# A change to a kernel

A Trainium2 kernel in Tile. Each change is traced through the code before it is run; then its result is given, and at the end why.

## The inputs

From the reference program:

~~~python
D_MODEL = 2048
BATCH = 1
SEQ = 128
DEPTH = 2
DEC_BATCH = 1
DEC_SEQ = 128
PAST_LEN = 128
GRID_W = 64
HEAD_DIM = 128
MLA_HEADS = D_MODEL // (2 * HEAD_DIM)
MLA_Q_LORA = 3 * D_MODEL // 8
MLA_KV_LORA = D_MODEL // 4
MLA_NOPE_DIM = 128
MLA_ROPE_DIM = 64
MLA_V_DIM = 128
GQA_HEADS = D_MODEL // (2 * HEAD_DIM)
GQA_KV_HEADS = 2
DIFF_HEADS = D_MODEL // (2 * HEAD_DIM)
D_FF = ((8 * D_MODEL // 3 + 255) // 256) * 256
CONV_W = 3
ROPE_BASE = 10000.0
EPS = 1e-6
Q_BLOCK = 128
N_EVEN = (DEPTH + 1) // 2
N_ODD = DEPTH // 2
N_IN_AB = MLA_Q_LORA + MLA_KV_LORA + MLA_ROPE_DIM + (GQA_HEADS + 2 * GQA_KV_HEADS) * HEAD_DIM
N_IN_C = DIFF_HEADS * (2 * HEAD_DIM + 2 * HEAD_DIM + 2 * HEAD_DIM)
MLA_SCALE = (MLA_NOPE_DIM + MLA_ROPE_DIM) ** -0.5
HEAD_SCALE = HEAD_DIM ** -0.5
kernel_name = "hybrid_mla_gqa_diffattn_convffn_prefix_dit_step"
~~~

The reference program's inputs, by name, type and shape:

~~~text
x_prompt: float32 [1, 128, 2048]
x_sample: float32 [1, 128, 2048]
cache_mla_ckv: float32 [1, 1, 128, 512]
cache_mla_krope: float32 [1, 1, 128, 64]
cache_gqa_k: float32 [1, 1, 128, 2, 128]
cache_gqa_v: float32 [1, 1, 128, 2, 128]
cache_diff_k: float32 [1, 1, 128, 8, 2, 128]
cache_diff_v: float32 [1, 1, 128, 8, 256]
c: float32 [1, 2048]
c_ctx: float32 [2048]
w_ada: float32 [2, 2048, 12288]
b_ada: float32 [2, 12288]
g_norm_mix: float32 [2, 2048]
g_norm_ffn: float32 [2, 2048]
w_in_ab: float32 [1, 2048, 2880]
g_mla_q: float32 [1, 768]
w_mla_q_up: float32 [1, 768, 1536]
g_mla_kv: float32 [1, 512]
w_mla_kv_up: float32 [1, 512, 2048]
g_gqa_q: float32 [1, 128]
g_gqa_k: float32 [1, 128]
w_out_ab: float32 [1, 2048, 2048]
w_in_c: float32 [1, 2048, 6144]
lambda_q1: float32 [1, 128]
lambda_k1: float32 [1, 128]
lambda_q2: float32 [1, 128]
lambda_k2: float32 [1, 128]
g_diff_sub: float32 [1, 256]
w_out_c: float32 [1, 2048, 2048]
w_ffn_up: float32 [2, 2048, 11264]
w_ffn_conv: float32 [2, 3, 11264]
b_ffn_conv: float32 [2, 11264]
w_ffn_down: float32 [2, 5632, 2048]
g_final: float32 [2048]
~~~

## The kernel

This version passes the check below. Parts that the changes do not touch are left out, as marked.

~~~python
import math
from contextlib import ExitStack, contextmanager
import numpy as np
import concourse.bass as bass
import concourse.tile as tile
from concourse import mybir
from concourse._compat import with_exitstack
F32 = mybir.dt.float32
F32R = mybir.dt.float32r
BF16 = mybir.dt.bfloat16
AF = mybir.ActivationFunctionType
ALU = mybir.AluOpType
AX = mybir.AxisListType
PSUM = bass.MemoryType.PSUM
P = 128
D = 2048
KD = D // P
T = 128
NT = 2 * T
ROW = 2 * NT
SHIFT = 448
NL = 2
GRID_W = 64
EPS = 1e-6
MLA_SCALE = (128 + 64) ** -0.5
HEAD_SCALE = 128 ** -0.5
D_FF = 5632
NFF = D_FF // P
NQ = 2
KQ = NFF // NQ
TB = 16
LAMBDA_INIT = 0.8 - 0.6 * math.exp(-0.3 * 1)
_FIELDS = [
    ("ident", 128), ("ones", 128), ("inv", 5), ("mhalf", 16),
    ("rch", 128), ("rsh", 128), ("rcm", 128), ("rsm", 128),
    ("cond", 32), ("bada", NL * 6 * KD),
    ("gmix", NL * KD), ("gffn", NL * KD), ("gfin", 16),
# ... lines 38 to 40 left out
_AT = {}
# ... lines 42 to 45 left out
NCONST = _n
RATE = {"in": 0.5, "in3": 0.25, "heads": 0.85, "out0": 1.2, "c": 0.7, "outc": 0.7}
FRATE = {"up": 0.7, "down": 1.42}
PEW = {"heads": 1.0, "out0": 1.0, "c": 0.5}
QUIET = [4, 3, 3]
LATE = 3
FINE = 4
LAG = 2
AS_MADE = [(c, i - LAG * c) for i in range(KD + 2 * LAG) for c in (2, 1, 0) if 0 <= i - LAG * c < KD]
IN_TURN = ([(c, k) for k in range(12) for c in range(3)] + [(c, k) for c in range(3) for k in range(12, KD)])
LAST_LATE = ([(c, k) for c in range(3) for k in range(8)] + [(c, k) for c in range(3) for k in range(8, 14)]
             + [(c, k) for c in range(3) for k in range(14, KD)])
ROWS = [(0, j, q) for q in range(4) for j in (1, 0)]
# ... lines 59 to 63 left out
FEATS = [(0, 5, 1), (0, 5, 2), (0, 5, 3)]
# ... lines 65 to 67 left out
RLIMIT = {"ab": 20, "ffn0": 21, "c": 32, "ffn1": 33}
FLIMIT = {"ab": 0, "ffn0": 12, "c": 12, "ffn1": 15}
SUMMED = [22, 23, 24, 26, 27, 28, 30, 31]
INV = {2048: 0, 768: 1, 512: 2, 128: 3, 256: 4}
ENGINES = ["SP", "PE", "Activation", "DVE", "Pool"]
HOP = 120.0
BATCH = 600.0
PATIENCE = 2500.0
AHEAD = 450
REACH = 300
SLACK = 800.0
LEAD = 150
class Wall:
    engine = None
    def __init__(self, pools):
        self.pools, self.need, self.after, self.est = pools, None, [], 0.0
def AS_IS(i):
    return i
def size(ap):
    n = 1
    for s in ap.ap[1:]:
        n *= s[1]
    return n
# ... lines 91 to 100 left out
    at = b.offset % row
# ... lines 102 to 116 left out
class Op:
    def __init__(self, n, ins):
        self.n, self.ins = n, ins
        self.engine = str(ins.engine).split(".")[-1]
        self.after = []
# ... lines 122 to 128 left out
        self.bytes = 0
        if self.engine == "SP":
            o = ins.outs[0]
            self.bytes = 4 * size(o) * o.ap[0][1]
            self.cost = 330.0
        elif kind == "InstMatmult":
            mv = ins.ins[0]
            n = size(mv)
            self.main = mv.dtype == F32R
            self.late = 170.0
            if self.main:
                self.cost = n * 0.4427
                self.lo = ins.ins[1].bass_ap.tensor.name.startswith("wl")
            elif ins.outs[0].ap[0][1] == 32:
                self.cost = 0.43 * n
            else:
                self.cost = max((1 if ins.is_transpose else 2) * (n * 0.843 + 1), 110.0)
        elif self.engine == "DVE":
            if kind == "InstCustomDveAnt":
                self.cost, self.late, self.low = 138 + 1.042 * w, 160.0, True
            elif kind == "InstTensorScalarPtr" and two == 1 and w >= 128 and len(aps) <= 3:
                self.cost, self.late = 140 + 0.5 * w, 80.0
            else:
                self.cost, self.late = 80 + 1.045 * w, 80.0
            if aps[-1].ap[0][1] < 128:
                self.cost, self.late = self.cost + 95, 0.0
        elif self.engine == "Activation":
            self.cost, self.late = 160 + 0.84 * w, 40.0
            if kind == "InstActivation":
                self.cost += 60 + 140 * (len(ins.outs) > 1)
        else:
            self.cost = 1150.0 if kind == "InstTensorTensor" and w < 8 else 650 + 2.7 * w
class Order:
    def __init__(self, tc, nc):
        self.tc, self.nc = tc, nc
        self.home, self.turn = {}, {}
        self.gone, self.wall = {}, {}
    def tile(self, pl, ap, tag, bufs):
        name = ap.tensor.name
        key = (pl.id, tag)
        line = self.turn.setdefault(key, [])
        self.home[name] = (key, len(line), bufs or pl._bufs, pl.id, pl.space == PSUM)
        line.append(name)
    @contextmanager
    def pool(self, **kw):
        space = kw.get("space")
        with self.tc.tile_pool(**kw) as p:
            self.wall[p.id] = Wall(self.gone.get(space, ()))
            yield p
        self.gone[space] = self.gone.get(space, ()) + (p.id,)
    def settle(self):
        block = [i for i in self.nc.cur_bb.bb.instructions if type(i).__name__ != "BassTilePoolBoundary"]
        ops = [Op(n, i) for n, i in enumerate(block)]
        self.depend(ops)
        for line in self.place(ops).values():
            for a, b in zip(line, line[1:]):
                self.tie(b, a)
        for line in self.turn.values():
            firsts = [self.first[n] for n in line if n in self.first]
            for a, b in zip(firsts, firsts[1:]):
                if a.engine != b.engine:
                    self.tie(b, a)
    def tie(self, b, a):
        self.tc.add_manual_dep(b.ins, a.ins.name, mybir.DependencyInfo(
            mybir.DependencyClass.NoSync, mybir.DependencyReason.DATA), reason="order")
    def depend(self, ops):
        wrote, read, users = {}, {}, {}
        self.first = {}
        pool_users, walls = {}, []
        for op in ops:
            op.uses = []
            for aps, out in ((op.ins.ins, False), (op.ins.outs, True)):
                for a in aps:
                    b = getattr(a, "bass_ap", None)
                    if b is not None and b.tensor.name in self.home:
                        op.uses.append((b, out))
                        users.setdefault(b.tensor.name, {})[op] = True
                        pool_users.setdefault(self.home[b.tensor.name][3], {})[op] = True
        for op in ops:
            need = {}
            for b, out in op.uses:
                name = b.tensor.name
                m = 1 if self.home[name][4] else mask(b)
                for w, o in wrote.get(name, ()):
                    if w & m:
                        need[o] = True
                if m == 1 and not out:
                    for r, o in read.get(name, ()):
                        if o.engine == op.engine:
                            need.setdefault(o, False)
                if out:
                    for r, o in read.get(name, ()):
                        if r & m:
                            need[o] = True
                    wrote[name] = [(w, o) for w, o in wrote.get(name, ()) if w & ~m] + [(m, op)]
                    read[name] = [(r, o) for r, o in read.get(name, ()) if r & ~m]
                else:
                    read.setdefault(name, []).append((m, op))
                if name in self.first:
                    need.setdefault(self.first[name], False)
                else:
                    self.first[name] = op
                    key, n, bufs, pid, _ = self.home[name]
                    line = self.turn[key]
                    if n and line[n - 1] in self.first:
                        need.setdefault(self.first[line[n - 1]], False)
                    if n >= bufs:
                        for o in users.get(line[n - bufs], ()):
                            need.setdefault(o, True)
                    elif pid in self.wall:
                        wall = self.wall[pid]
                        if wall.need is None:
                            wall.need = {o: False for q in wall.pools for o in pool_users.get(q, ())}
                            walls.append(wall)
                        need[wall] = False
            need.pop(op, None)
            op.need = need
        for op in walls + ops:
            for o in op.need:
                o.after.append(op)
        self.walls = walls
    def place(self, ops):
        lines = {}
        ready = {}
        for op in self.walls + ops:
            op.left = len(op.need)
        done_walls = [w for w in self.walls if not w.left]
        def release(o, x):
            o.est = max(o.est, x)
            o.left -= 1
            if not o.left:
                if isinstance(o, Wall):
                    for k in o.after:
                        release(k, o.est)
                else:
                    ready.setdefault(o.engine, []).append(o)
                    dirty.add(o.engine)
        dirty = set(ENGINES)
        for op in ops:
            if not op.left:
                ready.setdefault(op.engine, []).append(op)
                op.est = 0.0
        engines = ENGINES
        for w in done_walls:
            for k in w.after:
                release(k, 0.0)
        mains = [o for o in ops if o.main]
        front = 0
        free = {e: 0.0 for e in engines}
        best = {e: None for e in engines}
        mode = ["r"]
        end_dma = [0.0]
        def choose(e):
            c = ready.get(e)
            if c and e != "PE":
                limit = mains[front].n + (AHEAD if e == "SP" else REACH) if front < len(mains) else 1 << 30
                c = [o for o in c if o.n <= limit]
            if not c:
                return None
            t = free[e]
            now = [o for o in c if o.est <= t + 30]
            if e == "PE":
                big = [o for o in now if o.main]
                sides = [o for o in now if not o.main]
                if big:
                    nxt = min(big, key=lambda o: o.n)
                    ripe = [o for o in sides if o.est + (0 if mode[0] == "f" else SLACK) <= t and o.n < nxt.n + LEAD]
                    if ripe and (mode[0] == "f" or nxt.lo and (sum(o.cost for o in ripe) >= BATCH
                                                               or t - min(o.est for o in ripe) >= PATIENCE)):
                        return t, min(ripe, key=lambda o: o.n)
                    return t, nxt
                if sides:
                    return t, min(sides, key=lambda o: o.n)
            elif now:
                o = min(now, key=lambda o: o.n)
                if o.low:
                    soon = [k for k in c if not k.low and k.est < t + o.cost * 0.5 and k.n < o.n + 400]
                    if soon:
                        o = min(soon, key=lambda k: k.est)
                        return o.est, o
                return t, o
# ... lines 310 to 312 left out
        while left:
# ... lines 314 to 332 left out
            free[e] = t + cost
            op.set = True
            dirty.add(e)
            if op.main:
# ... lines 337 to 339 left out
            for o in op.after:
                data = o.need[op] and not (e == "PE" and o.engine == "PE")
                release(o, (done + (35 if o.engine == e else HOP)) if data else t)
        return lines
@with_exitstack
def step_kernel(ctx: ExitStack, tc: tile.TileContext, A: dict):
# ... lines 346 to 348 left out
    keep = ctx.enter_context(tc.tile_pool(name="keep", bufs=1))
    wpool = ctx.enter_context(tc.tile_pool(name="wpool", bufs=3))
    tmp = ctx.enter_context(tc.tile_pool(name="tmp", bufs=2))
    small = ctx.enter_context(tc.tile_pool(name="small", bufs=4))
    pacc = ctx.enter_context(tc.tile_pool(name="pacc", bufs=3, space=PSUM))
    pmisc = ctx.enter_context(tc.tile_pool(name="pmisc", bufs=1, space=PSUM))
    ppool = {}
    def banks(name):
        return order.pool(name=name, bufs=1, space=PSUM)
    uid = [0]
    def nm(s):
        uid[0] += 1
        return f"{s}_{uid[0]}"
    def T_(pl, shape, tag, dt=F32, bufs=None):
        kw = {} if bufs is None else {"bufs": bufs}
        ap = pl.tile(shape, dt, tag=tag, name=nm(tag), **kw)
        order.tile(pl, ap, tag, bufs)
        return ap
# ... lines 367 to 369 left out
    def C(name):
        a, w = _AT[name]
        return cst[:, a:a + w]
    ident, ones = C("ident"), C("ones")
    def inv(n):
        a = _AT["inv"][0] + INV[n]
        return cst[:, a:a + 1]
# ... lines 377 to 383 left out
    def load_cw(l):
        ada["cw"] = T_(keep, [P, 4, 2 * NFF], "convw")
        (sp.dma_start(out=ada["cw"], in_=A["wconv"][:, l]))
    chains = []
    def step():
        for g in list(chains):
            if next(g, chains) is chains:
                chains.remove(g)
    def start(g):
        if next(g, chains) is not chains:
            chains.append(g)
    def flush():
        while chains:
            step()
    def stat_init():
        return {"acc": None, "n": 0, "last": None}
    def stat_add(st, src, n):
        st["n"] += 1
        if st["n"] == 1:
            st["acc"] = T_(keep, [P, NT], "sqacc")
            act.activation(st["acc"], src, AF.Square)
            return
        sq = T_(tmp, [P, NT], "sq", bufs=2)
        act.activation(sq, src, AF.Square)
        if st["n"] == n:
            st["last"] = sq
        else:
            pool.tensor_tensor(out=st["acc"], in0=st["acc"], in1=sq, op=ALU.add)
    def rstd(cols, n, factor=1.0, out=None):
        v = T_(small, [P, 2], "rv")
        at = 0
        for ps in cols:
            w = n // len(cols)
            dve.tensor_scalar(out=v[:, at:at + w], in0=ps, scalar1=EPS, scalar2=factor ** -2,
                              op0=ALU.add, op1=ALU.mult)
            at += w
        r = T_(small, [P, 2], "rr") if out is None else out
        pool.tensor_tensor(out=r[:, :n], in0=v[:, :n], in1=C("mhalf")[:, :n], op=ALU.pow)
        return r
    def bank():
        return T_(pmisc, [P, 512], "misc")
    def att_bank():
        return T_(ppool["att"], [P, 512], "att", bufs=3)
    def stat_rstd(st, width, bank=bank, **kw):
        ps = bank()
        for g in range(2):
            t = slice(g * T, (g + 1) * T)
            pe.matmul(ps[:, g:g + 1], st["acc"][:, t], inv(width), start=True, stop=False)
            pe.matmul(ps[:, g:g + 1], st["last"][:, t], inv(width), start=False, stop=True)
        return rstd([ps[:, 0:2]], 2, **kw)
    def diagonal(r, cols):
        dg = T_(tmp, [P, 2 * T], "diag", bufs=1)
        for i, c in enumerate(cols):
            dve.tensor_scalar(out=dg[:, i * T:(i + 1) * T], in0=ident, scalar1=r[:, c:c + 1],
                              scalar2=None, op0=ALU.mult)
        return dg
    def spread(dg, cols=(0, 1), bank=bank):
        ps = bank()
        n = len(cols) * T
        pe.matmul(ps[:, :n], ones, dg[:, :n], start=True, stop=True)
        return ps[:, :n]
    def split(out_hi, out_lo, src, pin=lambda i: i):
        pin(act.copy(out_hi, src))
        pin(dve.tensor_tensor(out=out_lo, in0=src, in1=out_hi.bitcast(F32), op=ALU.subtract))
    fine = [False]
    class Weights:
        def __init__(self, src, nblk, per_tile, cycle=0):
            self.src, self.nblk, self.per = src, nblk, per_tile
            self.cycle = cycle
            self.at, self.blocks = 0, []
            self.half = None
        def load(self):
            raw = T_(wpool, [P, 4, 512], "raw").rearrange("p g n -> p (g n)")
            sp.dma_start(out=raw, in_=self.src[self.at])
            self.at += 1
            return raw
        def ahead(self, pin):
            if not self.half:
                self.half = [self.load(), 0]
            raw, lo = self.half
            self.blocks += self.halves(raw, lo, pin)
            self.half = None if lo else [raw, 8]
        def halves(self, raw, lo, pin=lambda i: i):
            wh = T_(wpool, [P, 1024], "wh", F32R, bufs=4)
            wl = T_(wpool, [P, 1024], "wl", F32R, bufs=4)
            split(wh, wl, raw[:, lo * P:(lo + 8) * P], pin)
            return [(wh[:, b * P:(b + 1) * P], wl[:, b * P:(b + 1) * P]) for b in range(8)]
# ... lines 471 to 500 left out
        ps = [T_(pacc, [P, 512], "acc") for _ in range(3)]
# ... lines 502 to 517 left out
        ps = T_(pacc, [P, 512], "acc")
# ... lines 519 to 534 left out
    def load_half(j, h, tag):
        raws = [T_(wpool, [P, 4, 512], tag, **({"bufs": 2} if tag == "araw" else {})) for _ in range(2)]
        for t, raw in enumerate(raws):
            sp.dma_start(out=raw, in_=A["w_ada"][0, j, 0, 2 * h + t])
        return [raw.rearrange("p g n -> p (g n)").rearrange("p (b n) -> p b n", b=8) for raw in raws]
    def half_unit(j, h, raws, pin=lambda i: i):
        ps = T_(ppool["ada"], [P, 512], "ada", bufs=1)
        for k in range(KD):
            g = k % 4
            pin(pe.matmul(ps[32 * g:32 * g + 32, :NT], condw[:, k, :], raws[k // 8][:, k % 8],
                          start=(k < 4), stop=(k >= KD - 4), skip_group_check=True))
        am = T_(tmp, [P, 512], "am", bufs=1)
        act.copy(am[:, :NT], ps[:, :NT])
        pt = T_(ppool["ada"], [P, 512], "ada", bufs=1)
        for b in range(2):
            pe.transpose(pt[:, b * P:(b + 1) * P], am[:, b * P:(b + 1) * P], ident)
        at = slice(2 * h, 2 * h + 2)
# ... lines 552 to 555 left out
        if j == 1:
            dve.scalar_tensor_tensor(out=scl[:, 0, 0, at], in0=out, scalar=1.0,
                                     in1=vector("gmix", 0, 0, 0)[:, at], op0=ALU.add, op1=ALU.mult)
        if h == 1:
            done.add((0, j, 0))
    def vector(name, l, j, q):
        at = (l * _AT[name][1] // NL) + j * KD + 4 * q
        return C(name)[:, at:at + 4, None].to_broadcast([P, 4, 2])
    def ada_finish(l, j, q):
        got = dict(ada)
        def copy():
            am = T_(tmp, [P, 512], "am", bufs=1)
            act.copy(am, got["ps"])
            got["am"] = am
        def turn(pin=None):
            pt = bank() if pin else T_(ppool["ada"], [P, 512], "ada", bufs=1)
            pin = pin or (lambda i: i)
            for b in range(4):
                pin(pe.transpose(pt[:, b * P:(b + 1) * P], got["am"][:, b * P:(b + 1) * P], ident))
            out = mod[:, l, j, 4 * q:4 * q + 4]
            dve.tensor_reduce(out=out, in_=pt.rearrange("p (b g r) -> p b r g", b=4, g=4)[:, :, 0:2],
                              axis=AX.X, op=ALU.add)
            biased(l, j, q)
        return [copy, turn]
    def biased(l, j, q):
        out = mod[:, l, j, 4 * q:4 * q + 4]
        dve.tensor_tensor(out=out, in0=out, in1=vector("bada", l, j, q), op=ALU.add)
        scales(l, j, q, out)
    def scales(l, j, q, out):
        if j in (1, 4):
            dve.scalar_tensor_tensor(out=scl[:, l, j // 4, 4 * q:4 * q + 4], in0=out, scalar=1.0,
                                     in1=vector("gmix" if j == 1 else "gffn", l, 0, q),
                                     op0=ALU.add, op1=ALU.mult)
        done.add((l, j, q))
    def load_row():
        sp.dma_start(out=condb, in_=A["condb"])
        for r in range(2):
            (act.activation(condb[:, r], condb[:, r], AF.Silu))
    def feature_sum(unit, t, c, raw, junk):
        l, j, q = unit
        (dve.tensor_tensor_reduce(
            out=junk, in0=raw, in1=condb[:, c].rearrange("p (g n) -> p g n", g=4), scale=1.0, scalar=0.0,
            op0=ALU.mult, op1=ALU.add, accum_out=mod[:, l, j, 4 * q + t, c:c + 1]))
    def feature_step():
        l, j, q = FEATS[feat["i"]]
# ... lines 601 to 611 left out
    def sum_rows(t, raw, ps=None):
        if t == 0:
            ada["ps"] = ps or T_(ppool["ada"], [P, 512], "ada", bufs=1)
        for g in range(4):
            i = pe.matmul(ada["ps"][32 * g:32 * g + 32, :], condw[:, 4 * t + g, :], raw[:, g],
                          start=(t == 0), stop=(t == 3), skip_group_check=True)
            if pinned[0]:
                (i)
# ... lines 620 to 633 left out
        raw = ada["raw"]
# ... lines 635 to 653 left out
    def pump(rows, feats=0.0, until=None):
        until = until or RLIMIT[stage[0]]
        step()
        ada["due"] += rows
        while ada["due"] >= 0.25:
            if ada["i"] >= until and not later:
                ada["due"] = 0.0
                break
            dve_or_none = ada["i"] >= until or ada["i"] in SUMMED
            ada["due"] -= 0.25 if dve_or_none else 0.25 * ada["pew"]
            row_step(until)
        feat["due"] += feats
        while feat["due"] >= 1.0 and feat["i"] < FLIMIT[stage[0]]:
            feat["due"] -= 1.0
            feature_step()
    def ensure(l, j, qs=range(4)):
        for u in [(l, j, q) for q in qs]:
            while u in ROWS and ada["i"] <= ROWS.index(u):
                row_step()
            while u in FEATS and u not in done:
                feature_step()
            while u not in done:
                later.pop(0)()
    def norm_scale(st):
        return spread(diagonal(stat_rstd(st, D), (0, 1)))
    def modulate(hx, rb, l, which, chunks, fixed=False):
        pin = AS_IS if fixed else lambda i: i
        lows = []
        def low(c, h):
            eng = dve if (c % 4 == 0 if fixed else c % 2 == 0) else pool
            pin(eng.tensor_tensor(out=hx[:, c, NT:2 * NT], in0=h, in1=hx[:, c, :NT].bitcast(F32),
                                  op=ALU.subtract))
        for c in chunks:
            h = T_(tmp, [P, NT], "nt", bufs=4)
            pin(dve.tensor_tensor(out=h, in0=x[:, c], in1=rb, op=ALU.mult))
            for g in range(2):
                s = slice(g * T, (g + 1) * T)
                a_ = scl[:, l, which, c, g:g + 1]
                b_ = mod[:, l, 3 * which, c, g:g + 1]
                if g == 0:
                    pin(dve.tensor_scalar(out=h[:, s], in0=h[:, s], scalar1=a_, scalar2=b_,
                                          op0=ALU.mult, op1=ALU.add))
                else:
                    pin(act.activation(h[:, s], h[:, s], AF.Identity, scale=a_, bias=b_))
            pin(act.copy(hx[:, c, :NT], h))
            lows.append((c, h))
            if not fixed or len(lows) > 1:
# ... lines 701 to 710 left out
        def load_tile(t):
            raw = tile_(t)
            sp.dma_start(out=raw, in_=A["w_ada"][u[0], u[1], u[2], t])
            return raw
# ... lines 715 to 724 left out
        def last_rows():
            sum_rows(3, raws[3])
            rest[0]()
        def turn():
            rest[1](AS_IS)
        ps = first_three(W, lambda k: hx[:, k, :NT], lambda k: hx[:, k, NT:2 * NT],
                         AS_MADE if fixed else IN_TURN, lambda: sum_rows(2, raws[2]), fixed)
# ... lines 732 to 734 left out
    def residual(ps, l, which, c, st=None):
        for g in range(2):
            s = slice(g * T, (g + 1) * T)
            dve.scalar_tensor_tensor(out=x[:, c, s], in0=ps[:, s],
                                     scalar=mod[:, l, 3 * which + 2, c, g:g + 1],
                                     in1=x[:, c, s], op0=ALU.mult, op1=ALU.add)
        if st is not None:
            stat_add(st, x[:, c], KD)
    def rope(dst, src, heads, half, cn, sn):
        cb = C(cn)[:, None, :].to_broadcast([P, heads, T])
        sn_ = C(sn)
        t = T_(tmp, [P, 2, T], "rope", bufs=1)
        for a in range(0, P, 2 * half):
            lo, hi = slice(a, a + half), slice(a + half, a + 2 * half)
            for to, of in ((hi, lo), (lo, hi)):
                dve.tensor_tensor(out=t[to, :heads], in0=src[of],
                                  in1=sn_[of, None, :].to_broadcast([half, heads, T]), op=ALU.mult)
        dve.tensor_tensor(out=dst, in0=src, in1=cb, op=ALU.mult)
        dve.tensor_tensor(out=dst, in0=dst, in1=t[:, :heads], op=ALU.add)
    def softmax_parts(s, mx, sums, rs, const, p):
        nmx = T_(small, [P, 2], "nmx")
        dve.tensor_reduce(out=mx[:, 0:1], in_=s[:, 0:T], axis=AX.X, op=ALU.max)
        dve.tensor_reduce(out=mx[:, 1:2], in_=s[:, T:3 * T], axis=AX.X, op=ALU.max)
        if rs is None:
            dve.tensor_scalar(out=nmx, in0=mx, scalar1=-const, scalar2=None, op0=ALU.mult)
        else:
            dve.scalar_tensor_tensor(out=nmx, in0=mx, scalar=-1.0, in1=rs, op0=ALU.mult, op1=ALU.mult)
        for g, c in ((0, slice(0, T)), (1, slice(T, 3 * T))):
            act.activation(p[:, c], s[:, c], AF.Exp, bias=nmx[:, g:g + 1],
                           scale=const if rs is None else rs[:, g:g + 1],
                           accum_out=sums[:, g:g + 1])
    def transposed(pl, p):
        pt = T_(ppool["att"], [P, 512], "att", bufs=3)
        for b in range(3):
            pe.transpose(pt[:, b * T:(b + 1) * T], p[:, b * T:(b + 1) * T], ident)
        o = T_(pl, [P, 3 * T], "pT", bufs=2)
        act.copy(o, pt[:, :3 * T])
        return o
    def head_ab(pl, pairs, rs, v, hx, c):
        s = T_(ppool["att"], [P, 512], "att", bufs=3)
        for g, ks in ((0, slice(0, T)), (1, slice(T, 3 * T))):
            for i, (q, k) in enumerate(pairs):
                pe.matmul(s[:, ks], q[:, g * T:(g + 1) * T], k[:, ks],
                          start=(i == 0), stop=(i == len(pairs) - 1))
        mx = T_(small, [P, 2], "mx")
# ... lines 780 to 783 left out
        dve.reciprocal(out=rec, in_=sums)
        dve.tensor_scalar(out=p[:, :T], in0=p[:, :T], scalar1=rec[:, 0:1], scalar2=None, op0=ALU.mult)
        dve.tensor_scalar(out=p[:, T:], in0=p[:, T:], scalar1=rec[:, 1:2], scalar2=None, op0=ALU.mult)
        yield
        pT = transposed(pl, p)
        yield
        o = T_(ppool["att"], [P, 512], "att", bufs=3)
        pe.matmul(o[:, 0:T], v(0), pT[:, 0:T], start=True, stop=True)
        pe.matmul(o[:, T:NT], v(1), pT[:, T:2 * T], start=True, stop=False)
        pe.matmul(o[:, T:NT], v(2), pT[:, 2 * T:], start=False, stop=True)
        split(hx[:, c, :NT], hx[:, c, NT:2 * NT], o[:, :NT])
    def mixer_ab(hx, rb0, st):
        l = 0
        with order.pool(name="ab", bufs=1) as ab:
            with order.pool(name="abp", bufs=1) as pj:
                T_(ab, [P, SHIFT // 4], "pad")
                kv_in = T_(ab, [P, 4, 2, 3 * T], "kv_in", F32R)
                ckc = T_(pj, [P, 4, T], "ckc")
                kr = T_(ab, [P, 3 * T], "kr")
                kg = T_(ab, [P, 2, 3 * T], "kg")
                vg = T_(ab, [P, 3, 2, P], "vg")
                def caches():
                    (sp.dma_start(out=ckc, in_=A["cache_ckv"]))
                    split(kv_in[:, :, 0, T:2 * T], kv_in[:, :, 1, T:2 * T], ckc)
                    (sp.dma_start(out=kr[:, T:2 * T], in_=A["cache_krope"]))
                    (sp.dma_start(out=kg[:, :, T:2 * T], in_=A["cache_gqa_k"]))
                    (sp.dma_start(out=vg[:, 1], in_=A["cache_gqa_v"]))
# ... lines 811 to 813 left out
                rsm = T_(ab, [P, 2], "rsmla")
                pr = T_(pj, [P, 15, NT], "proj")
                ck, kb, vb = pr[:, 6:10], pr[:, 11:13], pr[:, 13:15]
                sq, sk = stat_init(), stat_init()
                def queries(c):
                    stat_add(sq, pr[:, c], 6)
                    t = T_(tmp, [P, NT], "nt", bufs=4)
                    act.activation(t, pr[:, c], AF.Identity, scale=C("gmq")[:, c:c + 1])
                    act.copy(ql[:, c, :NT], t)
                    dve.tensor_tensor(out=ql[:, c, NT:], in0=t, in1=ql[:, c, :NT].bitcast(F32),
                                      op=ALU.subtract)
                    if c == 5:
                        yield
                        yield
                        stat_rstd(sq, 768, factor=MLA_SCALE, out=rsm)
                def latents(c):
                    stat_add(sk, ck[:, c], 4)
                    if c == 3:
# ... lines 832 to 838 left out
                        for i in range(4):
                            dve.scalar_tensor_tensor(out=ck[:, i], in0=ck[:, i],
                                                     scalar=C("gmkv")[:, i:i + 1],
                                                     in1=rb, op0=ALU.mult, op1=ALU.mult)
                            for g, to in ((0, slice(0, T)), (1, slice(2 * T, 3 * T))):
                                split(kv_in[:, i, 0, to], kv_in[:, i, 1, to],
                                      ck[:, i, g * T:(g + 1) * T])
                        sp.dma_start(out=A["o_ckv"], in_=ck[:, :, 0:T])
                def key_rope():
                    act.copy(kr[:, 0:T], pr[:, 10, 0:T])
                    sp.dma_start(out=A["o_krope"], in_=kr[0:64, 0:T])
                    rope(kr[:, None, 2 * T:], pr[:, 10:11, T:], 1, 32, "rcm", "rsm")
                    yield
                def keys(c):
# ... lines 853 to 856 left out
                    for g in range(2):
                        pe.matmul(pst[:, g:g + 1], s2[:, g * T:(g + 1) * T], inv(128),
                                  start=True, stop=True)
                    r = rstd([pst[:, 0:2]], 2)
                    yield
                    dg = diagonal(r, (0, 1))
                    yield
                    dve.scalar_tensor_tensor(out=kb[:, c], in0=kb[:, c], scalar=C("gkn"),
                                             in1=spread(dg), op0=ALU.mult, op1=ALU.mult)
                    act.copy(kg[:, c, 0:T], kb[:, c, 0:T])
                    rope(kg[:, c:c + 1, 2 * T:], kb[:, c:c + 1, T:], 1, 64, "rch", "rsh")
                    if c == 1:
                        sp.dma_start(out=A["o_gqa_k"], in_=kb[:, :, 0:T])
                def values(c):
                    pt = T_(ppool["att"], [P, 512], "att", bufs=3)
                    for g in range(2):
                        pe.transpose(pt[:, g * T:(g + 1) * T], vb[:, c, g * T:(g + 1) * T], ident)
                    act.copy(vg[:, 0, c], pt[:, 0:T])
                    act.copy(vg[:, 2, c], pt[:, T:NT])
                    if c == 1:
                        sp.dma_start(out=A["o_gqa_v"], in_=vg[:, 0])
                    yield
# ... lines 879 to 891 left out
                def part(W, k0, n, first, rate, between=None, **kw):
                    for c in range(23):
                        ps = gemm(W.chunk(), lambda k: hx[:, k0 + k, :NT], lambda k: hx[:, k0 + k, NT:2 * NT])
                        to = pr[:, c] if c < 15 else qb[:, c - 15]
                        if first:
                            act.copy(to, ps)
                        else:
                            dve.tensor_tensor(out=to, in0=to, in1=ps, op=ALU.add)
                        if between:
                            between(c)
                        pump(rate, **kw)
                second = {}
                def second_half(c):
                    if c == 2:
                        second[1] = load_half(1, 1, "araw")
                    elif c == 8:
                        half_unit(1, 1, second[1])
                        second[0] = load_half(0, 1, "araw")
                    elif c == 15:
                        half_unit(0, 1, second[0])
                    elif c > 15:
                        pump(2 * RATE["in"], until=4)
                for h in range(2):
                    modulate(hx, rb0, 0, 0, range(2 * h, 2 * h + 2))
                    W = Weights(A["w_in_ab"][3 * h:3 * h + 3], 2, 8, cycle=23)
                    if h == 0:
                        part(W, 0, 2, True, 0, second_half)
                    else:
                        part(W, 2, 2, False, 2 * RATE["in"], until=4)
                W = Weights(A["w_in_ab"][6:], 4, 4, cycle=23)
# ... lines 922 to 932 left out
            with order.pool(name="abh", bufs=1) as hp:
# ... lines 934 to 936 left out
                WQ = Weights(A["w_q_up"], 6, 2)
                WK = Weights(A["w_kv_up"], 4, 4)
# ... lines 939 to 941 left out
                def gqa_query(h):
                    s2 = T_(tmp, [P, NT], "sq", bufs=2)
                    act.activation(s2, qb[:, h], AF.Square)
                    act.activation(qb[:, h], qb[:, h], AF.Identity, scale=C("gqn"))
                    yield
                    pst = T_(pmisc, [P, 512], "misc")
                    for g in range(2):
                        pe.matmul(pst[:, g:g + 1], s2[:, g * T:(g + 1) * T], inv(128),
                                  start=True, stop=True)
                    rstd([pst[:, 0:2]], 2, HEAD_SCALE, rsb[:, h])
                    rope(qb[:, h:h + 1, T:], qb[:, h:h + 1, T:], 1, 64, "rch", "rsh")
                def gqa(h):
                    k = kg[:, h // 4]
                    return head_ab(hp, [(qb[:, h], k)], rsb[:, h], lambda b: vg[:, b, h // 4], o, 8 + h)
                def mla(h, qnh, qrh, knh, vh):
                    half = slice(64 * (h % 2), 64 * (h % 2) + 64)
                    return head_ab(hp, [(qnh, knh), (qrh[half], kr[half])], rsm,
                                   lambda b: vh[:, b], o, h)
                flush()
                start(gqa_query(0))
                for h in range(8):
                    if h % 2 == 0:
                        for i in range(2):
                            ps = gemm(WQ.chunk(), qh, qlo)
                            qn[h + i] = T_(hp, [P, NT], "qn", bufs=4)
                            act.copy(qn[h + i], ps)
                            pump(RATE["heads"])
                        ps = gemm(WQ.chunk(), qh, qlo)
                        ev = T_(tmp, [P, NT], "nt", bufs=4)
                        act.copy(ev, ps)
                        qr = T_(hp, [P, NT], "qr", bufs=2)
                        act.copy(qr[:, 0:T], ev[:, 0:T])
                        rope(qr[:, None, T:], ev[:, None, T:], 1, 32, "rcm", "rsm")
                        pump(RATE["heads"])
                    if h < 7:
                        start(gqa_query(h + 1))
                    start(gqa(h))
                    ps = gemm(WK.chunk(), kh, klo, 3 * T)
                    kn = T_(hp, [P, 3 * T], "kn", bufs=2)
                    act.copy(kn, ps)
                    pump(RATE["heads"])
                    ps = gemm(WK.chunk(), kh, klo, 3 * T)
                    vt = T_(hp, [P, 3 * T], "vt", bufs=2)
                    act.copy(vt, ps)
                    pump(RATE["heads"])
                    def values_and_head(h, vt, *a):
                        pt = T_(ppool["att"], [P, 512], "att", bufs=3)
                        for b in range(3):
                            pe.transpose(pt[:, b * T:(b + 1) * T], vt[:, b * T:(b + 1) * T], ident)
                        vm = T_(hp, [P, 3, P], "vm", bufs=2)
                        act.copy(vm.rearrange("p b d -> p (b d)"), pt[:, :3 * T])
                        yield
                        yield from mla(h, *a, vm)
                    start(values_and_head(h, vt, qn[h], qr, kn))
                flush()
        ensure(l, 2)
        ada["pew"] = PEW["out0"]
        W = Weights(A["w_out_ab"], KD, 1)
        oh, ol = (lambda k: o[:, k, :NT]), (lambda k: o[:, k, NT:2 * NT])
        for c in range(KD):
            fine[0] = c >= KD - QUIET[1]
            residual(gemm(W.chunk(), oh, ol, first=8), l, 0, c, st)
            pump(RATE["out0"] if c < KD - QUIET[1] else 0)
    def mixer_c(cp, hx, W, ready, todo, st):
        l = 1
        lm = T_(cp, [P, 2], "lm")
        la = C("lam")
        dve.tensor_tensor(out=lm, in0=la[:, 0:2], in1=la[:, 2:4], op=ALU.mult)
        ps = att_bank()
        (pe.matmul(ps[:, 0:2], ones, lm, start=True, stop=True))
        ex = T_(cp, [P, 2], "ex")
        act.activation(ex, ps[:, 0:2], AF.Exp)
        nlam = T_(cp, [P, 1], "nlam")
        dve.scalar_tensor_tensor(out=nlam, in0=ex[:, 1:2], scalar=-LAMBDA_INIT, in1=ex[:, 0:1],
                                 op0=ALU.add, op1=ALU.subtract)
        xh, xl = (lambda k: hx[:, k, :NT]), (lambda k: hx[:, k, NT:2 * NT])
        product = lambda: ready.pop(0) if ready else gemm(W.chunk(), xh, xl, between=todo.pop(0) if todo else None)
        T_(cp, [P, SHIFT // 4 - 24], "pad")
        o_all = T_(cp, [P, KD, ROW], "oall", F32R)
        def project(h):
            q = T_(cp, [P, 2, NT], "dq", bufs=2)
            k = T_(cp, [P, 2, 3 * T], "dk", bufs=2)
            v = T_(cp, [P, 3, 2 * P], "dv", bufs=2)
            sp.dma_start(out=k[:, :, T:2 * T], in_=A["cache_diff_k"][:, 2 * h:2 * h + 2])
            sp.dma_start(out=v[:, 1], in_=A["cache_diff_v"][:, h])
            quiet = h == 0
            fine[0] = False
            summed = h == 7 and ada["i"] in SUMMED and ada["t"] == 0
            rate = 0 if quiet or summed else RATE["c"]
            for dst, to in ((q, T), (k, 2 * T)):
                for i in range(2):
                    ev = T_(cp, [P, NT], "dev", bufs=2)
                    act.copy(ev, product())
                    act.copy(dst[:, i, 0:T], ev[:, 0:T])
                    rope(dst[:, i:i + 1, to:], ev[:, None, T:], 1, 64, "rch", "rsh")
                    pump(rate)
            sp.dma_start(out=A["o_diff_k"][:, 2 * h:2 * h + 2], in_=k[:, :, 0:T])
            pt = T_(ppool["att"], [P, 512], "att", bufs=3)
            for i in range(2):
                ev = T_(cp, [P, NT], "dev", bufs=2)
                act.copy(ev, product())
                pump(rate)
                for g in range(2):
                    pe.transpose(pt[:, g * NT + i * P:g * NT + (i + 1) * P],
                                 ev[:, g * T:(g + 1) * T], ident)
            act.copy(v[:, 0], pt[:, 0:NT])
            act.copy(v[:, 2], pt[:, NT:])
            sp.dma_start(out=A["o_diff_v"][:, h], in_=v[:, 0])
            return q, k, v
        def attend(h, q, k, v):
            mx = T_(small, [P, 2, 2], "dmx")
            sums = T_(small, [P, 2, 2], "dsums")
            pj = []
            for j in range(2):
                s = T_(ppool["att"], [P, 512], "att", bufs=3)
                for g, ks in ((0, slice(0, T)), (1, slice(T, 3 * T))):
                    pe.matmul(s[:, ks], q[:, j, g * T:(g + 1) * T], k[:, j, ks],
                              start=True, stop=True)
                p = T_(cp, [P, 3 * T], f"p{j}", bufs=1)
                softmax_parts(s, mx[:, j], sums[:, j], None, HEAD_SCALE, p)
                pj.append(p)
            rec = T_(small, [P, 2, 2], "drec")
            dve.reciprocal(out=rec, in_=sums)
            nl = T_(small, [P, 2], "nl")
            dve.tensor_scalar(out=nl, in0=rec[:, 1], scalar1=nlam, scalar2=None, op0=ALU.mult)
            for g, ks in ((0, slice(0, T)), (1, slice(T, 3 * T))):
                dve.tensor_scalar(out=pj[1][:, ks], in0=pj[1][:, ks], scalar1=nl[:, g:g + 1],
                                  scalar2=None, op0=ALU.mult)
                dve.scalar_tensor_tensor(out=pj[0][:, ks], in0=pj[0][:, ks],
                                         scalar=rec[:, 0, g:g + 1], in1=pj[1][:, ks],
                                         op0=ALU.mult, op1=ALU.add)
            yield
            pT = transposed(cp, pj[0])
            yield
            o = T_(ppool["att"], [P, 512], "att", bufs=3)
            pe.matmul(o[:, 0:NT], pT[:, 0:T], v[:, 0], start=True, stop=True)
            pe.matmul(o[:, NT:], pT[:, T:2 * T], v[:, 1], start=True, stop=False)
            pe.matmul(o[:, NT:], pT[:, 2 * T:], v[:, 2], start=False, stop=True)
            ss = T_(small, [P, 2], "ss")
            on = T_(cp, [P, 2, NT], "on", bufs=1)
            for g in range(2):
                act.activation(on[:, g], o[:, g * NT:(g + 1) * NT], AF.Square,
                               accum_out=ss[:, g:g + 1])
            var = T_(small, [P, 2], "var")
            k2 = (1.0 - LAMBDA_INIT) ** -2
            dve.tensor_scalar(out=var, in0=ss, scalar1=k2 / 256, scalar2=k2 * EPS,
                              op0=ALU.mult, op1=ALU.add)
            pool.tensor_tensor(out=var, in0=var, in1=C("mhalf")[:, 0:2], op=ALU.pow)
            for g in range(2):
                dve.scalar_tensor_tensor(out=on[:, g], in0=o[:, g * NT:(g + 1) * NT],
                                         scalar=var[:, g:g + 1], in1=C("gsub"),
                                         op0=ALU.mult, op1=ALU.mult)
            yield
            pt = T_(ppool["att"], [P, 512], "att", bufs=3)
            for i in range(2):
                for g in range(2):
                    pe.transpose(pt[:, i * NT + g * T:i * NT + (g + 1) * T],
                                 on[:, g, i * P:(i + 1) * P], ident)
            src = pt.rearrange("p (i t) -> p i t", i=2)
            split(o_all[:, 2 * h:2 * h + 2, :NT], o_all[:, 2 * h:2 * h + 2, NT:2 * NT], src)
        for h in range(8):
            start(attend(h, *project(h)))
        flush()
        ensure(l, 2)
        W = Weights(A["w_out_c"], KD, 1)
        oh, ol = (lambda k: o_all[:, k, :NT]), (lambda k: o_all[:, k, NT:2 * NT])
        ready = first_three(W, oh, ol, LAST_LATE)
        for c in range(KD):
            fine[0] = c >= KD - QUIET[2]
            residual(ready.pop(0) if ready else gemm(W.chunk(), oh, ol), l, 0, c, st)
            pump(RATE["outc"] if c < KD - QUIET[2] else 0)
        ensure(l, 4)
        ensure(l, 3)
        while later:
            later.pop(0)()
    def ffn(hx, W, ready, todo, l, st):
        xh, xl = (lambda k: hx[:, k, :NT]), (lambda k: hx[:, k, NT:2 * NT])
        product = lambda: ready.pop(0) if ready else gemm(W.chunk(), xh, xl, between=todo.pop(0) if todo else None)
        WD = Weights(A["w_down"][l], KQ, TB)
        cw = ada["cw"]
        with order.pool(name=f"ffn{l}", bufs=1) as fp, banks(f"pffn{l}") as pf:
            feat["pool"] = pf
            feat["due"] = 0.0
            T_(fp, [P, SHIFT // 4], "pad")
            def conv(m):
                early = l > 0 and bool(ready)
                pin = AS_IS if early else lambda i: i
                ps = product()
                y = T_(fp, [P, NT], "cv", bufs=3)
                pin(act.activation(y, ps, AF.Identity, scale=cw[:, 1, m:m + 1], bias=cw[:, 3, m:m + 1]))
                y3 = y.rearrange("p (g t) -> p g t", g=2)
                p3 = ps.rearrange("p (g t) -> p g t", g=2)
                pin(dve.scalar_tensor_tensor(out=y3[:, :, 1:], in0=p3[:, :, :T - 1],
                                             scalar=cw[:, 0, m:m + 1], in1=y3[:, :, 1:],
                                             op0=ALU.mult, op1=ALU.add))
                pin(dve.scalar_tensor_tensor(out=y3[:, :, :T - 1], in0=p3[:, :, 1:],
                                             scalar=cw[:, 2, m:m + 1], in1=y3[:, :, :T - 1],
                                             op0=ALU.mult, op1=ALU.add))
                if early:
                    W.ahead(pin)
                return y
            def up(q):
                gs = []
                for i in range(q * KQ, (q + 1) * KQ):
                    rate = 0 if i < LATE else FRATE["up"]
                    fine[0] = False
                    gate = conv(i)
                    pump(0, rate)
                    val = conv(NFF + i)
                    pump(0, rate)
                    act.activation(gate, gate, AF.Silu)
                    dve.tensor_tensor(out=val, in0=gate, in1=val, op=ALU.mult)
                    g = T_(fp, [P, ROW], "g", F32R, bufs=KQ)
                    split(g[:, :NT], g[:, NT:2 * NT], val)
                    gs.append(g)
                    if l == 0 and i == LATE - 1:
                        load_row()
                return gs
            def down(gs, q):
                for c in range(KD):
                    quiet = q == NQ - 1 and c >= KD - QUIET[0]
                    fine[0] = quiet
                    ps = gemm(WD.chunk(), lambda k: gs[k][:, :NT], lambda k: gs[k][:, NT:2 * NT])
                    residual(ps, l, 1, c, st if q == NQ - 1 else None)
                    pump(0, 0 if quiet else FRATE["down"])
# ... lines 1167 to 1173 left out
    with banks("pab") as ppool["ada"]:
# ... lines 1175 to 1178 left out
        ps = [bank(), att_bank()]
# ... lines 1180 to 1190 left out
        W = Weights(A["w_up"][0], KD, 1)
# ... lines 1192 to 1196 left out
    with order.pool(name="cc", bufs=1) as cp, banks("pc") as ppool["ada"]:
        ada["pool"] = cp
        ppool["att"] = ppool["ada"]
        W = Weights(A["w_in_c"], KD, 1)
        hx, ready, todo = modulated(st, 1, 0, W, True)
        load_cw(1)
        st = stat_init()
        ada["pew"] = PEW["c"]
        mixer_c(cp, hx, W, ready, todo, st)
        W = Weights(A["w_up"][1], KD, 1)
        hx, ready, todo = modulated(st, 1, 1, W, True)
    stage[0] = "ffn1"
    st = stat_init()
    ffn(hx, W, ready, todo, 1, st)
    rb = norm_scale(st)
    for c in range(KD):
        dve.scalar_tensor_tensor(out=x[:, c], in0=x[:, c], scalar=C("gfin")[:, c:c + 1], in1=rb,
                                 op0=ALU.mult, op1=ALU.mult)
        if c % 4 == 3:
            sp.dma_start(out=A["o_y"][:, c - 3:c + 1], in_=x[:, c - 3:c + 1])
    order.settle()
def _rope_tables(rot_dim):
    n_rows = T // GRID_W
    row = np.repeat(np.arange(n_rows), GRID_W).astype(np.float32)
    col = np.tile(np.arange(GRID_W), n_rows).astype(np.float32)
    n_freq = rot_dim // 4
    freqs = np.float32(10000.0) ** (-np.arange(n_freq, dtype=np.float32) / np.float32(n_freq))
    ang = np.concatenate([row[:, None] * freqs, col[:, None] * freqs], axis=-1).astype(np.float32)
    c, s = np.cos(ang).T, np.sin(ang).T
    reps = P // rot_dim
    return (np.concatenate([c, c] * reps).astype(np.float32),
            np.concatenate([s, -s] * reps).astype(np.float32))
def _feat(v):
    v = v.reshape(*v.shape[:-1], -1, P)
    return np.moveaxis(v, -1, 0)
def _blocks(w, order, per_tile):
    k, m = w.shape
    w = w.reshape(k // P, P, m // P, P)[:, :, order]
    w = w.transpose(2, 1, 0, 3)
    n = len(order)
    w = w.reshape(n // per_tile, per_tile, P, k).transpose(0, 2, 1, 3)
    return np.ascontiguousarray(w.reshape(n // per_tile, P, per_tile * k))
def _tiles(*chunks):
    b = np.concatenate([c.reshape(len(c), P, -1, P).swapaxes(1, 2).reshape(-1, P, P) for c in chunks])
    return b.reshape(-1, TB, P, P).swapaxes(1, 2).reshape(-1, P, TB * P)
def _layout(i):
# ... lines 1243 to 1245 left out
    f["inv"] = np.tile(np.array([1 / n for n in INV], np.float32), (P, 1))
    f["mhalf"] = np.full((P, 16), -0.5, np.float32)
    f["rch"], f["rsh"] = _rope_tables(128)
    f["rcm"], f["rsm"] = _rope_tables(64)
    f["cond"] = np.stack([_feat(i["c_ctx"]), _feat(i["c"][0])], -1)
# ... lines 1251 to 1268 left out
    a["cache_diff_v"] = i["cache_diff_v"][0, 0]
    a["w_ada"] = i["w_ada"].reshape(NL, 4, 4, P, 6, 4, 512).transpose(0, 4, 5, 1, 3, 2, 6).copy()
    for j in (1, 0):
        w = i["w_ada"][0][:, j * D:j * D + 512].reshape(2, 8, P, 2, 256)
# ... lines 1273 to 1299 left out
_OUTS = {
# ... lines 1301 to 1303 left out
def kernel(**inputs):
# ... lines 1305 to 1308 left out
    A = {}
    for n, a in arrays.items():
        A[n] = nc.dram_tensor(n, a.shape, F32, kind="ExternalInput").ap()
    for n, s in _OUTS.items():
        A[n] = nc.dram_tensor(n, s, F32, kind="ExternalOutput").ap()
    with tile.TileContext(nc, schedule_with_timeline_sim=True) as tc:
        step_kernel(tc, A)
    r = _run(nc, [arrays], core_ids=[0]).results[0]
# ... lines 1317 to 1327 left out
~~~

## The check

Each version is built for the chip and then run in the instruction-level simulator with its race detector on. The run must end, and the outputs must be finite and agree with the reference within bounds. A version can fail by a data race, a semaphore race, a deadlock, NaN or inf, wrong values, a read of memory that it has not written, or a refusal by the build. The simulator fills memory that was never written with NaN and refuses most reads of bytes that still belong to an earlier tile. Tile gives a tile its slot at its first write; tiles of one tag take their slots in the order in which the code first writes them, while other ready work may be reordered; a deadlock over slots is found when the kernel is built. The race detector takes semaphore waits and drains, with what follows from them, as order. Queue order serves between TensorE's matmuls and transposes, except in the row-tile case below; on another engine it does not order a compute instruction's write after an earlier compute instruction's read, whatever the distance. It also counts as data races, when nothing orders them, two engines on one PSUM bank and 32-partition quadrant, reads included; two matmuls from different row tiles of one tiling mode into one bank and quadrant; and two Pool instructions in which different Q7 cores both read or both write the same 16 partitions, the cores being counted from each operand's start partition. A wait on an engine's compute instruction covers its earlier compute instructions. Most reads of SBUF or PSUM bytes last written under another tensor's name are refused, padding included.

## Change 1, to the kernel above

~~~diff
--- before.py
+++ after.py
@@ -1030,10 +1030,15 @@
             rate = 0 if quiet or summed else RATE["c"]
             for dst, to in ((q, T), (k, 2 * T)):
                 for i in range(2):
-                    ev = T_(cp, [P, NT], "dev", bufs=2)
-                    act.copy(ev, product())
-                    act.copy(dst[:, i, 0:T], ev[:, 0:T])
-                    rope(dst[:, i:i + 1, to:], ev[:, None, T:], 1, 64, "rch", "rsh")
+                    ps = product()
+                    sh = T_(cp, [P, T], "dsh", bufs=2)
+                    act.copy(sh[64:], ps[:64, T:])
+                    act.copy(sh[:64], ps[64:, T:])
+                    act.copy(dst[:, i, 0:T], ps[:, 0:T])
+                    turned = dst[:, i, to:to + T]
+                    dve.tensor_tensor(out=turned, in0=ps[:, T:], in1=C("rch"), op=ALU.mult)
+                    dve.tensor_tensor(out=sh, in0=sh, in1=C("rsh"), op=ALU.mult)
+                    dve.tensor_tensor(out=turned, in0=turned, in1=sh, op=ALU.subtract)
                     pump(rate)
             sp.dma_start(out=A["o_diff_k"][:, 2 * h:2 * h + 2], in_=k[:, :, 0:T])
             pt = T_(ppool["att"], [P, 512], "att", bufs=3)
@@ -1065,8 +1070,7 @@
             nl = T_(small, [P, 2], "nl")
             dve.tensor_scalar(out=nl, in0=rec[:, 1], scalar1=nlam, scalar2=None, op0=ALU.mult)
             for g, ks in ((0, slice(0, T)), (1, slice(T, 3 * T))):
-                dve.tensor_scalar(out=pj[1][:, ks], in0=pj[1][:, ks], scalar1=nl[:, g:g + 1],
-                                  scalar2=None, op0=ALU.mult)
+                act.activation(pj[1][:, ks], pj[1][:, ks], AF.Identity, scale=nl[:, g:g + 1])
                 dve.scalar_tensor_tensor(out=pj[0][:, ks], in0=pj[0][:, ks],
                                          scalar=rec[:, 0, g:g + 1], in1=pj[1][:, ks],
                                          op0=ALU.mult, op1=ALU.add)
~~~

### Trace

1. The diff, hunk by hunk.
   - Hunk 1, `project`, the four q/k products of each head. The evacuation `act.copy(ev, product())` goes. The PSUM tile `ps` (tag "acc", `bufs=3`) is now read directly by three ACT copies and one DVE multiply. A new tag "dsh" `[P, T]`, `bufs=2`, appears in `cp`. `rope` is replaced by two multiplies and a subtract. Tag "dev" stays for the two v products.
   - Hunk 2, `attend`. The scaling of `pj[1][:, ks]` by `nl[:, g:g + 1]` moves from DVE to ACT, in place.

2. Rope arithmetic. Does a subtract with `rsh` give the same rotation? `_rope_tables(128)` has `reps = 1`, so the second table is `[s, -s]`.
   - Old code: `t[hi] = src[lo]*s` and `t[lo] = src[hi]*(-s)`, then an add. That gives lo `= lo*c - hi*s` and hi `= hi*c + lo*s`.
   - New code: `sh[64:] = ps[:64, T:]`, `sh[:64] = ps[64:, T:]`. Multiplying by `rsh` gives `sh[lo] = hi*s` and `sh[hi] = -lo*s`. Subtracting gives lo `= lo*c - hi*s` and hi `= hi*c + lo*s`.
   The signs agree.

3. Indices. For q, `to = T` and the tile has 256 columns, so `dst[:, i, T:2T]` is the old `to:` range. For k, `to = 2T` of 384, so `2T:3T`. Columns `T:2T` of k still come from the cache DMA. `dst[:, i, 0:T]` still takes the first 128 columns. All of `sh` is written by the two half copies before its in-place multiply reads it, so no unwritten byte is read.

4. Operand legality. ACT reads PSUM partitions 0-63 and writes SBUF 64-127, and the reverse; each operand starts at 0 or 64 and covers 64 partitions. The old `rope` moved by 64 partitions on DVE in the same manner. The multiply `in0=ps[:, T:]`, `in1=C("rch")` has one PSUM input and one SBUF input. `sh` and `rsh` are both SBUF from partition 0. All dtypes are 4 bytes. No operand looks refusable.

5. Hunk 2. `nl` is `[P, 2]`, so the scale is `[P, 1]`; `AF.Identity` with an AP scale and no bias is already used with `C("gmq")`. `Exp` on ACT writes `pj[1]`, DVE produces `nl`, ACT scales, DVE's `scalar_tensor_tensor` reads. These are data edges in SBUF that both Tile and `depend` see. The value is the same product in fp32.

6. Space. "dsh" adds 2 x 512 = 1024 bytes per partition. The total in `cp` cannot be formed, since `row_step` is partly left out. Growth is small and nothing printed points to an overflow.

7. Slots. "dsh" tiles are first written by ACT in code order. Trip 0 (q, i=0) takes slot 0, trip 1 slot 1, and trip 2 (k, i=0) needs trip 0's readers, the two DVE ops, finished. `depend` sees this by `n >= bufs` with every user of the older tile. The "acc" tiles have four readers instead of one, and all are registered as users, so a bank's reuse waits for them all. No cycle comes from slots alone.

8. The PSUM readers. What orders the DVE multiply against the three ACT copies of the same bank? The DVE op reads `ps[:, T:]` and writes `turned`; the copies write `sh` and `dst[:, i, 0:T]`. No data passes from any copy to this multiply. The later `sh` multiply and the subtract do need the copies, but this first multiply does not. Elsewhere in the printed code, a bank read by two engines has a data edge between the reads: in `split` DVE reads `out_hi`, in `conv` DVE reads `y`, in `softmax_parts` ACT reads `nmx`, and in `attend` DVE needs `var`. This is a new shape of access.

9. The Trainium skill's PSUM page says that two engines on one bank and quadrant collide, reads against reads included. Tile serializes any same-bank pair of two engines within a tensor. So Tile should add an edge copies -> multiply, in traced order: all three copies stand before the multiply. On that ground the bank race itself closes.

10. Does the kernel's own ordering know this edge? In `depend`, a read adds writers, then `if m == 1 and not out:` adds earlier readers only under `if o.engine == op.engine`. The ACT copies are not in the need set of the DVE multiply. So `place` treats the multiply as ready when the matmuls finish, at the same time as the copies. `settle` then ties every engine's line: `for a, b in zip(line, line[1:]): self.tie(b, a)`. These ties are fixed edges, chosen without Tile's edge.

11. Can the two edge sets make a cycle? Number times from the readiness of `ps`. With `160 + 0.84 * w`, a 128-wide ACT op costs at least 267 ns, so three copies take about 800 ns or more. The DVE multiply costs `80 + 1.045*128`, about 214 ns, and can be placed at 0 on an idle DVE. Let Y be a small DVE op of the previous head's attention, such as `nmx`, ready at about 150. It is placed on DVE at 214 and done near 300. Its ACT consumer Z, the `Exp`, is ready after `HOP` = 120, plus the late term of 80, near 500. The third copy starts near 534 or later. `choose` takes `min(now, key=lambda o: o.n)`, and Z, traced before this product, has the lower `n`, so Z goes before the third copy.

12. The edges then are: Y after the multiply (DVE line), Z after Y (data), third copy after Z (ACT line), multiply after the third copy (Tile's bank edge). That is a closed loop. Even without an idle DVE, any ACT backlog widens the window.

13. How often can this arise? Heads 0 to 7 give 4 such products each, 32 in all. From head 1 on, the chain `attend(h-1)` is stepped by `pump` between products. Its PE side ops may be held back by `SLACK`, `BATCH` and `PATIENCE` (600 to 2500 ns) into a later product, so its DVE/ACT pairs are spread over the evacuation windows. The reciprocal, `nl`, the new ACT scaling, `Exp` and the norm's DVE/ACT pair all have the Y -> Z form. Head 0 has no earlier attention chain, so its four products are mild. `place` and `gemm` are partly left out, so the exact instant cannot be computed.

14. The other reading: if Tile put no edge between reads on two engines, the multiply and a copy would meet in one bank, a race. The stated serialization speaks against that and makes the loop the first failure.

15. Weighing. Values, indices, legality and slots close. The riskiest access is `in0=ps[:, T:]` on DVE beside ACT's reads of `ps`: its bank edge is missing from `depend`, while `settle` freezes line orders that can contradict it. One contradiction among about 28 products suffices, and the build would meet it before any simulation. A deadlock is the forecast, with a bank race as second choice and a lucky consistent order as the way to pass.

Verdict before the run: it deadlocks (chance of passing: 32 in 100).

### Result

The version deadlocked.

~~~text
DeadlockException: Deadlock detected!
Tile raw_2096_14582 (needed by I-14583, InstDMACopy from kernel.py::481) is waiting for a slot of tag 'raw' of pool 'wpool' (bufs=3); all of that tag's slots are held by raw_2046_14299, raw_2069_14412, raw_2077_14482.
Tile acc_2064_14347 (needed by I-14348, InstMatmult from kernel.py::523) is waiting for a slot of tag 'acc' of pool 'pacc' (bufs=3); all of that tag's slots are held by acc_2031_14124, acc_2032_14125, acc_2033_14126.
Tile dsh_2061_14336 (needed by I-14337, InstTensorCopy from kernel.py::1035) is waiting for a slot of tag 'dsh' of pool 'cc' (bufs=2); all of that tag's slots are held by dsh_2059_14322, dsh_2060_14329.
If the tiles on a line above must be live at the same time, raise bufs= for their tag or give some of them another tag.
  line 1318, in kernel: with tile.TileContext(nc, schedule_with_timeline_sim=True) as tc:
~~~

## Trying a fix

Step 10 names it: `depend` drops the multiply's edge to ACT's reads. `acc_2031` to `acc_2033` and `dsh_2059`, `dsh_2060` place the jam in head 0: likely the multiply on `acc_2033` leads DVE's line, while its copies need `dsh_2061`. `depend` must supply Tile's edge.

~~~diff
--- before.py
+++ after.py
@@ -215,6 +215,5 @@
                 if m == 1 and not out:
                     for r, o in read.get(name, ()):
-                        if o.engine == op.engine:
-                            need.setdefault(o, False)
+                        need.setdefault(o, o.engine != op.engine)
                 if out:
                     for r, o in read.get(name, ()):
~~~

Each multiply now becomes ready in `place` only after its three ACT copies, so the third one follows `dsh_2061` and the release of `dsh_2059`; the fixed lines then agree with Tile's bank edges. Printed banks with two reading engines already had data edges between them, so the rest of the order should move little. No slot or byte is added. The risk left is a different order mismatch in left-out lines, or a fault that the deadlock hid. Chance of passing: 77 in 100.

The patched version passed the check.

The pass confirms that `place` has to know Tile's edge between readers; it does not prove the exact loop, whose instants rest on left-out lines, and the patched version was not run on a chip. The patch cures the fault and keeps both hunks; the edges it adds in `depend` between two engines' reads of one PSUM bank are ones that Tile keeps anyway. "its copies need `dsh_2061`" is too wide: only two of the three write `sh`. No other printed place needs mending.

## Why change 1 failed

The rule that decides the case is that Tile serializes two engines on one PSUM bank within a tensor, reads included, and an engine line frozen by `settle` must not contradict that. It comes from Tile's stated handling of banks. Before the change `act.copy(ev, product())` gave each of these product banks one reader, so the gap in `depend` did no harm there.

On a chip. The build stops while the instructions are being ordered, so no program exists and nothing reaches a chip.

The trace in hindsight. Steps 9 and 10 decided it: Tile's bank edge, absent from `depend`, against frozen lines.

Step 13 is false in "its four products are mild": the stuck products are head 0's first three. It is also false in giving "the norm's DVE/ACT pair" the Y -> Z form: there ACT writes `ss` for DVE, and DVE's results go to Pool and to TensorE, not straight to ACT. Step 15 repeats the error about head 0 with "among about 28 products", which leaves head 0 out. Step 10 is too broad in "The ACT copies are not in the need set of the DVE multiply": in the first `q` product of a head the third copy is the first write of `q`, so `need.setdefault(self.first[name], False)` puts it there; for `k` the first write is the cache DMA.

The loop of steps 11 and 12, through an earlier head's attention, was a guess about instants, resting partly on the left-out `place`. Step 7 had the missing piece, that trip 2 needs trip 0's readers.

The result settles the order in step 14: the build met a loop first. The bank race feared there is absent from the patched version.

To carry over. When a change lets a second engine read a PSUM bank with no data edge between the readers, check whether the kernel's own ordering code carries the read-against-read edge that Tile adds. If it does not, follow the frozen engine lines together with any new tag of few slots.
